# A change to a kernel

A Trainium2 kernel in raw Bass. Each change is traced through the code before it is run; then its result is given, and at the end why.

## The inputs

From the reference program:

~~~python
D_MODEL = 1024
BATCH = 1
SEQ = 256
DEPTH = 2
N_META = 16
GRID_W = 64
GLA_HEADS = 4
GLA_DK = 64
GLA_DV = 128
GLA_KEY = GLA_HEADS * GLA_DK
GLA_VAL = GLA_HEADS * GLA_DV
GLA_RANK = 16
GLA_TAU = 16.0
CHUNK = 64
ATT_HEADS = 8
ATT_KV_HEADS = 2
HEAD_DIM = 64
ATT_Q = ATT_HEADS * HEAD_DIM
ATT_KV = ATT_KV_HEADS * HEAD_DIM
Q_BLOCK = 128
ROPE_THETA = 10000.0
D_FF = 2816
EPS = 1e-6
IN_SIZES = (GLA_KEY, GLA_KEY, GLA_VAL, GLA_VAL, GLA_RANK, GLA_RANK,
            ATT_Q, ATT_KV, ATT_KV, D_MODEL, D_MODEL)
D_IN = sum(IN_SIZES)
SPLIT_POINTS = tuple(int(s) for s in np.cumsum(IN_SIZES)[:-1])
N_MIXERS = 2
N_CONV_LAYERS = (DEPTH + N_MIXERS - 1) // N_MIXERS
N_ATTN_LAYERS = DEPTH // N_MIXERS
CONV_WIDTH = 3
N_HEADS = 16
KV_LATENT = 128
N_IDX_HEADS = 8
IDX_DIM = 64
TOPK_MAX = 256
ATTN_IN_WIDTH = N_HEADS * KV_LATENT + KV_LATENT + N_IDX_HEADS * IDX_DIM + IDX_DIM + N_IDX_HEADS
N_BUCKETS = 32
MAX_DISTANCE = 128
N_GROUPS = 8
EXPERTS_PER_GROUP = 8
LN_EPS = 1e-5
def setup_inputs(seed=0):
    out = dict(first_inputs(seed))
    for name, value in second_inputs(seed + 1).items():
        if name != "x":
            out[name + "_2"] = value
    return out
def setup_inputs(seed=0):
    import zlib
    import numpy as np
    out = dict(_drawn_inputs(seed))
    spreads = {}
    factors = {'gla_gn': 3.408,
     'q_norm': 8.0,
     'k_norm': 8.0,
     'b_merge': 7.234,
     'kv_norm_g_2': 8.0,
     'kidx_ln_g_2': 6.977,
     'kidx_ln_b_2': 8.0,
     'router_bg_2': 8.0,
     'router_be_2': 8.0}
    for name, (base, spread) in spreads.items():
        noise = np.random.default_rng([zlib.crc32(name.encode()), seed]).standard_normal(out[name].shape)
        drawn = base * np.exp(spread * noise) if base else spread * noise
        out[name] = __import__('jax').numpy.asarray(drawn.astype(out[name].dtype))
    for name, factor in factors.items():
        out[name] = (out[name] * factor).astype(out[name].dtype)
    return out
~~~

## The kernel

This version passes the check below. Parts that the changes do not touch are left out, as marked.

~~~python
# ... lines 1 to 4 stand in the diff
ALU = mybir.AluOpType
ACT = mybir.ActivationFunctionType
AX = mybir.AxisListType
F32 = mybir.dt.float32
I32 = mybir.dt.int32
P = 128
D = 1024
KD = D // P
SEQ, META = 256, 16
# ... lines 14 to 21 left out
NH2 = 16
TOPK = 64
ALPHA = 4.0 ** 0.25
BIG = 1.0e30
# ... lines 26 to 34 stand in the diff
    def __init__(self):
        self.at, self.n = {}, 0
    def add(self, name, n):
        self.at[name] = (self.n, n)
# ... lines 39 to 41 left out
        return buf[0:rows, a:a + n]
def const_layout():
    c = Layout()
    for name, n in (("ident", 128), ("ones", 128), ("mean_d", 128), ("mean128", 128), ("mean64", 128),
# ... lines 46 to 52 stand in the diff
    s = Layout()
    for name, n in (("gains", 48), ("final", 8), ("gla_b", 8), ("gla_gn", 8), ("qn", 2), ("kn", 2),
                    ("bmerge", 32), ("convk", 24), ("kvg", 1), ("kig", 1), ("kib", 1), ("rb", 144),
                    ("ln1g", 16), ("ln1b", 16), ("ln2g", 16), ("ln2b", 16), ("rel", NH2), ("gla_w", 512)):
        s.add(name, n)
    return s
def constants():
    c = const_layout()
    out = np.zeros((P, c.n), np.float32)
    def put(name, v):
        a, n = c.at[name]
        v = np.asarray(v, np.float32)
        out[:v.shape[0], a:a + n] = v
    p = np.arange(P)
    put("ident", np.eye(P))
    put("ones", np.ones((P, P)))
# ... lines 69 to 78 left out
    put("before", p[:, None] < p[None])
    put("sum4", (p[:, None] % 32) == np.arange(32)[None])
    put("low", (p[:, None] % 64) <= np.arange(64)[None])
    put("high", (p[:, None] % 64) >= np.arange(64)[None])
    inv = np.float32(10000.0) ** (-np.arange(0, 32, 2, dtype=np.float32) / np.float32(32))
    tok = np.arange(SEQ)
# ... lines 85 to 92 left out
    rs = np.ones((P, T))
# ... lines 94 to 96 left out
    s = np.arange(SEQ)
    causal = (s[None, None] <= t[:, :, None]).astype(np.float32)
    put("causal", causal.reshape(P, 512))
    put("future", ((1 - causal) * np.float32(-BIG)).reshape(P, 512))
    dist = np.maximum(255 - np.arange(384), 0)
    f = np.maximum(dist, 1).astype(np.float32)
    large = 16 + (np.log(f / np.float32(16)) / np.float32(np.log(8.0)) * np.float32(16)).astype(np.int32)
# ... lines 104 to 116 stand in the diff
        self.eng, self.own, self.sent, self.seen, self.last = eng, own, {}, {}, None
    def done(self, ins, sem=None):
        sem = sem or self.own
        self.sent[sem] = self.sent.get(sem, 0) + 1
        ins.then_inc(sem, 1)
        self.last = (sem, self.sent[sem])
    def settle(self):
        self.eng.wait_ge(*self.last)
    def need(self, sem, k=1):
        self.seen[sem] = self.seen.get(sem, 0) + k
        self.eng.wait_ge(sem, self.seen[sem])
def weight_plan(w):
    plan = []
    def rows(src, a=None, b=None):
        v = src.rearrange("(k p) n -> p k n", p=P)
        return v if a is None else v[:, :, a:b]
    def cols(label, src, ranges):
        def view(buf):
# ... lines 135 to 137 left out
            for a, b in ranges:
                out.append((v[:, :, at:at + b - a], rows(src, a, b)))
                at += b - a
            return out
        plan.append((label, view))
    def ffn(l, j):
        for g in range(NF // 2):
            def up(buf, g=g):
# ... lines 146 to 148 left out
            plan.append((("up", l, j, g), up))
        for c in range(4):
            for h in range(2):
                def down(buf, c=c, h=h):
                    v = buf[:, 0:11 * 256].rearrange("p (k n) -> p k n", k=11)
                    return [(v, rows(w["ffn_w_down"][l, j][h * 11 * P:(h + 1) * 11 * P], c * 256, c * 256 + 256))]
                plan.append((("down", l, j, c, h), down))
    def tall(label, src, kk):
        def view(buf):
            return [(buf[:, 0:kk * D].rearrange("p (k n) -> p k n", k=kk), rows(src))]
        plan.append((label, view))
# ... lines 160 to 178 left out
    plan.append((("moe", 0), None))
# ... lines 180 to 184 left out
    for c in range(4):
# ... lines 186 to 188 left out
        plan.append((("d_out", c), view))
    plan.append((("moe", 1), None))
    return plan
ARENA_N = 24300
def build_model(nc, w, cst_dram, small_dram, h0_dram, table_dram, out_dram):
    CL, SL = const_layout(), small_layout()
    with ExitStack() as ctx:
        def sb(name, shape, dt=F32):
            return ctx.enter_context(nc.sbuf_tensor(name, shape, dt))
        def sem(name):
            return ctx.enter_context(nc.semaphore(name))
        CST, SM = sb("CST", [P, CL.n]), sb("SM", [P, SL.n])
        H = sb("H", [P, KD, T])
        XN = sb("XN", [P, KD, T])
# ... lines 203 to 209 stand in the diff
        X2, R2 = H[:, :, 0:SEQ], XN[:, :, 0:SEQ]
        def const(name, rows=P):
            return CL(CST, name, rows)
        def small(name, rows=P):
            return SL(SM, name, rows)
        class Arena:
            def __init__(self, start=0):
                self.n = start
# ... lines 218 to 225 left out
        bank_full = {e: [sem(f"bank{b}_full_{e}") for b in range(8)] for e in ("act", "dve")}
        bank_free = {e: [sem(f"bank{b}_free_{e}") for b in range(8)] for e in ("act", "dve")}
        act_step, dve_step = sem("act_step"), sem("dve_step")
        w_ready = [sem(f"w_ready{i}") for i in range(RING)]
        half_used = sem("down_half_used")
        x_at = {}
        loaded = sem("loaded")
        h_tile = sem("h_tile")
        sum_tile = sem("sum_tile")
        x_tile = sem("x_tile")
        sq_ready = sem("sq_ready")
        std_ready = sem("std_ready")
        xn_ready = sem("xn_ready")
        silu_ready = sem("silu_ready")
        hid_ready = sem("hid_ready")
        a2d, a2p = sem("act_result_for_dve"), sem("act_result_for_pe")
        d2a, d2p = sem("dve_result_for_act"), sem("dve_result_for_pe")
        rows_done = sem("products_from_other_rows_done")
        pv_done = sem("values_product_done")
# ... lines 245 to 258 stand in the diff
        for label, view in plan:
            if view is None:
                where[label], count[0] = (0, count[0] + 32, list(owner)), count[0] + 32
                n, owner = 0, [None] * RING
                continue
            s = n % RING
            n += 1
            count[s] += 16 * len(view(RING_B[s]))
            where[label] = (s, count[s], owner[s])
            owner[s] = label
        last_use = {}
# ... lines 270 to 286 left out
        CK, CKN, CKT, KX, KN2, WI = a(SEQ), a(SEQ), a(2, P), a(SEQ), a(SEQ), a(2, 8)
        QI, Q2, O2 = a(4, SEQ), a(NH2, SEQ), a(NH2, SEQ)
        SC, WK, MSK = a(2, SEQ), a(2, SEQ), a(2, SEQ)
# ... lines 290 to 305 stand in the diff
            held = {}
            def claim(b):
                if b in held:
                    st.need(bank_free[held.pop(b)][b])
            def products(b, reader, freer, groups):
                claim(b)
                for g in groups:
                    if g is None:
                        st.done(ins, rows_done)
                        st.settle()
                        continue
                    for i, (o, l, r) in enumerate(g):
                        ins = nc.tensor.matmul(o, l, r, start=(i == 0), stop=(i == len(g) - 1))
                st.done(ins, bank_full[reader][b])
                if freer:
                    held[b] = freer
            def turns(b, reader, freer, items):
                claim(b)
                for o, i in items:
                    n = i.shape[0]
                    ins = nc.tensor.transpose(o, i, const("ident", n)[:, 0:n])
# ... lines 327 to 329 left out
            def slot(label):
                s, ready, _ = where[label]
                pe.wait_ge(w_ready[s], ready)
                return RING_B[s]
            def used(label):
                last_use[label] = st.last
            def cols_of(label, n):
                return slot(label)[:, 0:KD * n].rearrange("p (k n) -> p k n", k=KD)
            def rows(x, n=T):
                return [x[:, k, 0:n] for k in range(KD)]
            def column_means(b, wgt, tiles, reader):
                claim(b)
                for k, x in enumerate(tiles):
                    st.need(sq_ready)
                    ins = nc.tensor.matmul(bank[b][:, 0:x.shape[1]], const(wgt), x, start=(k == 0),
# ... lines 345 to 348 left out
            def layer_norm(b):
                claim(b)
                for k in range(KD):
                    st.need(sum_tile)
                    ins = nc.tensor.matmul(bank[b][:, 0:SEQ], const("mean_d"), R2[:, k, :], start=(k == 0),
# ... lines 354 to 599 left out
            def attention():
# ... lines 601 to 630 left out
                for n in range(16):
                    t, h = n // 8, n % 8
                    hp = 64 * (h % 2)
                    products(n % 2, "act", "dve",
                             [[(bank[n % 2][:, 0:P * (t + 1)], QI[hp:hp + 64, h // 2, t * P:(t + 1) * P],
                                KN2[hp:hp + 64, 0:P * (t + 1)])]])
                for c in range(2, 4):
                    v = cols_of(("d_q", c), 512)
                    for m in range(4):
                        products(3 + m, "act", "act",
                                 [[(bank[3 + m][:, 0:SEQ], v[:, k, m * P:(m + 1) * P], x) for k, x in enumerate(xs)]])
# ... lines 642 to 645 left out
                def scores(n):
                    h, t = units[n]
                    products(n % 2, "dve", "dve",
# ... lines 649 to 678 left out
                for c in range(4):
                    v = slot(("d_out", c))[:, :].rearrange("p (k n) -> p k n", k=NH2)
                    for m in range(2):
                        b = 6 + m
                        products(b, "dve", "dve",
                                 [[(bank[b][:, 0:SEQ], v[:, q, m * P:(m + 1) * P], O2[:, q, :]) for q in range(NH2)]])
                    used(("d_out", c))
            def experts(l):
                s, ready, _ = where[("moe", l)]
                pe.wait_ge(w_ready[0], ready)
                products(0, "dve", "dve",
                         [[(bank[0][:, t * 72:(t + 1) * 72], X2[:, k, t * P:(t + 1) * P], RW[:, k, :])
                           for k in range(KD)] for t in range(2)])
                for q in range(4):
                    turns(4 + q, "act", "act",
                          [(bank[4 + q][:, kk * P:(kk + 1) * P],
                            X2[:, (q % 2) * 4 + kk, q // 2 * P:(q // 2 + 1) * P]) for kk in range(4)])
                st.need(d2p)
                B = bank[1]
                products(1, "dve", "dve",
                         [[(B[:, 0:64], const("before"), MA[:, 2, 0, :])],
# ... lines 700 to 706 stand in the diff
                             [[(bank[(3, 0)[q]][:, i * P:(i + 1) * P], const("ones"), DG[:, 4 * q + i, :])]
                              for i in range(4)])
# ... lines 709 to 778 stand in the diff
                for b in range(4):
                    claim(b)
                for k in range(KD):
# ... lines 782 to 799 left out
        def _(act):
            st = Steps(act, act_step)
            A = nc.scalar.activation
            def mark(s):
                st.settle()
                st.done(act.nop(), s)
            def copy(out, b, view, s=None):
                st.need(bank_full["act"][b])
                st.done(A(out, view, ACT.Copy), s or bank_free["act"][b])
            def squares(first=False):
                for k in range(KD):
                    if not first:
                        st.need(h_tile)
                    st.done(A(SQ[:, k, :], H[:, k, :], ACT.Square), sq_ready)
            def deviation(out, b, eps, n, s):
                st.need(bank_full["act"][b])
                st.done(A(out, bank[b][:, 0:n], ACT.Sqrt, bias=const(eps)), s)
            def rms_norm(first=False):
                squares(first)
                deviation(RS[:, :], 7, "eps_rms", T, std_ready)
            def layer_norm(b):
                st.need(d2a)
                for k in range(KD):
                    st.done(A(SQ[:, k, 0:SEQ], R2[:, k, :], ACT.Square), sq_ready)
                deviation(RS[:, 0:SEQ], b + 1, "eps_ln", SEQ, std_ready)
            def ffn(first=False):
                rms_norm(first)
# ... lines 827 to 901 left out
            def convolution():
                for k in range(KD):
# ... lines 904 to 907 left out
                    st.done(A(CV_C[:, k % 2, :], bank[b][:, 0:SEQ], ACT.Copy), bank_free["act"][b])
                    mark(a2d)
                st.need(d2a, 2)
            def attention():
                st.need(d2a)
                st.done(A(SQ[:, 0, 0:SEQ], CK, ACT.Square), a2p)
# ... lines 914 to 916 left out
                st.done(A(SQ[:, 1, 0:SEQ], KX, ACT.Square), a2p)
                deviation(SQ[:, 0, 0:SEQ], 0, "eps_rms", SEQ, a2d)
                deviation(SQ[:, 1, 0:SEQ], 1, "eps_ln", SEQ, a2d)
# ... lines 920 to 922 left out
                for n in range(16):
                    ns = P * (n // 8 + 1)
                    st.need(bank_full["act"][n % 2])
                    st.done(A(RL[:, n % 2, 0:ns], bank[n % 2][:, 0:ns], ACT.Relu, scale=0.125), a2d)
# ... lines 927 to 929 left out
                for n in range(len(units) + 3):
                    if n < len(units):
# ... lines 932 to 934 left out
                        st.done(A(PR2[:, n % 2, 0:ns], LG2[:, n % 2, 0:ns], ACT.Exp,
# ... lines 936 to 943 left out
            def experts(l):
                for q in range(4):
                    copy(XTOK[:, q // 2, (q % 2) * 512:(q % 2) * 512 + 512], 4 + q, bank[4 + q][:, :])
                for x in (E8, G8[:, 0:2, 0:1]):
                    st.need(d2a)
                    st.done(A(x, x, ACT.Exp), a2d)
                for q, b in ((0, 3), (1, 0)):
# ... lines 951 to 977 stand in the diff
            bias_rows()
            for l in range(2):
                ffn(first=(l == 0))
# ... lines 981 to 992 left out
        def _(dve):
            st = Steps(dve, dve_step)
            v = nc.vector
            TT, TS, STT = v.tensor_tensor, v.tensor_scalar, v.scalar_tensor_tensor
            def mark(s):
                st.settle()
                st.done(dve.nop(), s)
            def then(ins, s=None):
                st.done(ins, s)
                st.settle()
# ... lines 1003 to 1006 left out
            def normed(gain, at, out, s, n=T):
                st.need(std_ready)
                then(v.reciprocal(RS[:, 0:n], RS[:, 0:n]))
                for k in range(KD):
                    st.done(STT(out[:, k, 0:n], H[:, k, 0:n], small(gain)[:, at + k:at + k + 1], RS[:, 0:n],
                                ALU.mult, ALU.mult), s)
            def layer_norm(b, gain, bias, i):
# ... lines 1014 to 1019 left out
                for k in range(KD):
                    at = i * KD + k
                    st.done(TS(X2[:, k, :], R2[:, k, :], small(gain)[:, at:at + 1], small(bias)[:, at:at + 1],
                               ALU.mult, ALU.add), x_tile)
            def sum_from(b, k):
                st.need(bank_full["dve"][b])
                st.done(STT(R2[:, k, :], X2[:, k, :], ALPHA, bank[b][:, 0:SEQ], ALU.mult, ALU.add), sum_tile)
# ... lines 1027 to 1040 left out
            def mixer(l):
# ... lines 1042 to 1089 left out
                for n in range(len(units) + 2):
# ... lines 1091 to 1101 left out
                    if n >= 2:
# ... lines 1103 to 1105 left out
                        src = bank[b][:, 0:256].rearrange("p (a b) -> p a b", a=2)
# ... lines 1107 to 1121 left out
                for s in range(4):
                    for d in range(2):
# ... lines 1124 to 1126 left out
                        src = bank[b][:, q * 256:q * 256 + 256]
# ... lines 1128 to 1179 left out
            def attention():
# ... lines 1181 to 1207 left out
                for t in range(2):
                    ns = P * (t + 1)
                    sc, wk = SC[:, t, 0:ns], WK[:, t, 0:ns]
                    for r in range(TOPK // 8):
                        src = sc if r == 0 else wk
# ... lines 1213 to 1220 left out
                for n in range(len(units) + 1):
# ... lines 1222 to 1231 left out
                    if n >= 1:
# ... lines 1233 to 1236 left out
                        st.done(TS(PR2[:, m % 2, 0:ns], PR2[:, m % 2, 0:ns], ST2[:, s, 3:4], None, ALU.mult), d2p)
                for k in range(KD):
                    sum_from(6 + k % 2, k)
            def first_best(x, best, out, scr):
                then(v.tensor_reduce(best, x, AX.X, ALU.max))
                then(TT(scr, x, best.to_broadcast([P, 2, 8]), ALU.is_ge))
                then(TT(scr, scr, bcast(const("rev8"), 2), ALU.mult))
                then(v.tensor_reduce(G8[:, 0:2, 1:2], scr, AX.X, ALU.max))
                then(TT(out, scr, G8[:, 0:2, 1:2].to_broadcast([P, 2, 8]), ALU.is_equal))
            def experts(l):
# ... lines 1247 to 1254 left out
                then(TT(LG, bank[0][:, 0:144].rearrange("p (a b) -> p a b", a=2), bcast(rb, 2), ALU.add),
# ... lines 1256 to 1258 left out
                for t in range(2):
# ... lines 1260 to 1262 left out
                    then(v.tensor_reduce(ES[:, t, :].unsqueeze(2), TMP[:, t, :].rearrange("p (g e) -> p e g", g=8),
                                         AX.X, ALU.add))
                first_best(ES, v1, OH[:, 0], SCR8)
                then(STT(ES, OH[:, 0], -BIG, ES, ALU.mult, ALU.add))
                first_best(ES, v2, OH[:, 1], SCR8)
                st.need(a2d)
                then(v.tensor_reduce(gsum, E8, AX.X, ALU.add))
# ... lines 1270 to 1272 left out
                then(TS(pay1, exv, 1.0, None, ALU.add))
# ... lines 1274 to 1280 left out
                st.done(TT(MA[:, 2], MA[:, 0], MA[:, 1], ALU.add), d2p)
                st.need(bank_full["dve"][1])
                then(TT(CMP, inner(bank[1][:, 128:192], 8), bcast(const("steps8"), 64), ALU.is_gt))
                then(v.tensor_reduce(CNT[:, 0, :].unsqueeze(2), CMP, AX.X, ALU.add))
                then(v.tensor_tensor_scan(CNT[:, 1, :], const("one"), CNT[:, 0, :], 0.0, ALU.mult, ALU.add))
                then(TT(CNT[:, 3, :], CNT[:, 1, :], const("ident")[:, 0:64], ALU.mult))
# ... lines 1287 to 1294 stand in the diff
                    then(v.tensor_reduce(slots[:, 2 * a_:2 * a_ + 2], TMP, AX.X, ALU.add))
                for i in range(8):
# ... lines 1297 to 1349 stand in the diff
            bias_rows()
            for l in range(2):
                ffn(l, 0)
# ... lines 1353 to 1366 left out
        def _(pool):
# ... lines 1368 to 1373 left out
            for h in range(0, NH2, 4):
                for t, dst in ((0, BIAS0), (1, BIAS1)):
                    n = P * (t + 1)
                    src = table_dram[h:h + 4, 0:P * 512].rearrange("h (p x) -> p h x", x=512)
                    pool.dma_start(dst[:, h:h + 4, :], src[:, :, 255 - P * t:255 - P * t + n]).then_inc(tbl_r, 16)
        @block.sync
        def _(sp):
# ... lines 1381 to 1418 stand in the diff
                for dst, src in view(RING_B[s]):
                    sp.dma_start(dst, src).then_inc(w_ready[s], 16)
            sp.wait_ge(x_tile, x_at["end"])
            sp.dma_start(out_dram, X2).then_inc(stored, 16)
            sp.wait_ge(stored, 16)
BIG_INPUTS = ["ffn_w_gate", "ffn_w_up", "ffn_w_down", "w_in", "w_pa", "w_pb", "w_out", "conv_w_in_2", "conv_w_out_2",
              "attn_w_in_2", "attn_w_out_2", "router_wg_2", "router_we_2", "exp_w1_2", "exp_w3_2", "exp_w2_2"]
def pack_smalls(x):
    s = small_layout()
    out = np.zeros((P, s.n), np.float32)
    def put(name, v):
        a, n = s.at[name]
        out[:v.shape[0], a:a + n] = v
# ... lines 1432 to 1434 left out
        return np.concatenate([v, v], axis=-1).T
# ... lines 1436 to 1448 left out
    for name in ("ln1g", "ln1b", "ln2g", "ln2b"):
        put(name, tiles(x[f"{name[:3]}_{name[3]}_2"]))
    put("rel", x["rel_bias_2"])
    a, _ = s.at["gla_w"]
# ... lines 1453 to 1456 left out
def kernel(**inputs):
    import concourse.bacc as bacc
    from concourse.bass_utils import run_bass_kernel_spmd
# ... lines 1460 to 1472 left out
~~~

## The check

Each version is built for the chip and then run in the instruction-level simulator with its race detector on. The run must end, and the outputs must be finite and agree with the reference within bounds. A version can fail by a data race, a semaphore race, a deadlock, NaN or inf, wrong values, a read of memory that it has not written, or a refusal by the build. The simulator fills memory that was never written with NaN and refuses most reads of bytes that still belong to an earlier tile.

## Change 1, to the kernel above

~~~diff
--- before.py
+++ after.py
@@ -1,4 +1,5 @@
 from contextlib import ExitStack
+from types import SimpleNamespace
 import numpy as np
 import concourse.bass as bass
 from concourse import mybir
@@ -26,9 +27,10 @@
 LOWEST = -3.0e38
 NE = 64
 SLOTS = 32
-NBLK = 80
+MORE = 16
+NBLK = NE + MORE
 GROUP = 4
-NG = NBLK // GROUP
+NG0, NG = NE // GROUP, NBLK // GROUP
 RING = 4
 SLOT = 4096
 class Layout:
@@ -46,7 +48,7 @@
                     ("swap", 128), ("before", 128), ("sum4", 32), ("low", 64), ("high", 64),
                     ("cos", T), ("sin", T), ("cosq", T), ("sinq", T), ("restart", T),
                     ("causal", 512), ("future", 512), ("onehot", 384), ("rev8", 8), ("steps8", 8), ("iota", 128),
-                    ("row32", 1), ("eps_rms", 1), ("eps_ln", 1), ("one", 64), ("blocks", NBLK)):
+                    ("row32", 1), ("eps_rms", 1), ("eps_ln", 1), ("one", 64), ("blocks", MORE), ("first", NE), ("late", NE), ("groups", 4)):
         c.add(name, n)
     return c
 def small_layout():
@@ -104,13 +106,16 @@
     bucket = np.where(dist < 16, dist, np.minimum(large, 31))
     put("onehot", bucket[None] == np.arange(32)[:, None])
     put("rev8", np.tile(8 - np.arange(8), (P, 1)))
-    put("steps8", np.tile(SLOTS * np.arange(8), (P, 1)))
+    put("steps8", np.tile(SLOTS * np.arange(1, 9), (P, 1)))
     put("iota", np.tile(np.arange(128), (P, 1)))
     put("row32", (p % 32)[:, None])
     put("eps_rms", np.full((P, 1), EPS_RMS))
     put("eps_ln", np.full((P, 1), EPS_LN))
     put("one", np.ones((P, 64)))
-    put("blocks", np.tile(np.arange(NBLK), (P, 1)))
+    put("blocks", np.tile(np.arange(MORE), (P, 1)))
+    put("first", np.tile(SLOTS * np.arange(NE), (P, 1)))
+    put("late", np.tile(SLOTS * (NE - 1 - np.arange(NE)), (P, 1)))
+    put("groups", np.tile(GROUP * np.arange(MORE // GROUP), (P, 1)))
     return out
 class Steps:
     def __init__(self, eng, own):
@@ -203,7 +208,7 @@
         SQ = sb("SQ", [P, KD, T])
         RS = sb("RS", [P, T])
         RW = sb("RW", [P, KD, 72])
-        IDS = sb("IDS", [1, NBLK], I32)
+        IDS = sb("IDS", [1, MORE + 1], I32)
         RING_B = [sb(f"wring{i}", [P, SLOT]) for i in range(RING)]
         ARENA = sb("ARENA", [P, ARENA_N])
         bank = [ctx.enter_context(nc.psum_tensor(f"bank{i}", [P, 512], F32)) for i in range(8)]
@@ -245,14 +250,16 @@
         gla_ready = sem("decayed_keys_ready")
         tbl_row, tbl_w, tbl_r = sem("bias_row_ready"), sem("bias_table_written"), sem("bias_table_read")
         ids_ready = sem("ids_ready")
-        m_w13 = [sem(f"moe_w13_ready{i}") for i in range(GROUP)]
-        m_w2 = [sem(f"moe_w2_ready{i}") for i in range(GROUP)]
-        m_sel, m_g_full, m_xg = sem("moe_select_ready"), sem("moe_gather_full"), sem("moe_gathered")
-        m_up, m_hs, m_t, m_sg, m_ht = (sem("moe_up_full"), sem("moe_up_copied"), sem("moe_turned"),
-                                       sem("moe_silu_ready"), sem("moe_hidden_ready"))
-        m_y, m_ys, m_put, m_added = (sem("moe_down_full"), sem("moe_down_copied"), sem("moe_put_ready"),
-                                     sem("moe_added"))
-        m_ps, m_ss = sem("moe_put_step"), sem("moe_select_step")
+        M = []
+        for l in range(2):
+            M.append(SimpleNamespace(
+                w13=[sem(f"moe{l}_w13_ready{i}") for i in range(GROUP)],
+                w2=[sem(f"moe{l}_w2_ready{i}") for i in range(GROUP)],
+                **{k: sem(f"moe{l}_{name}") for k, name in (
+                    ("sel", "select_ready"), ("g_full", "gather_full"), ("xg", "gathered"), ("up", "up_full"),
+                    ("hs", "up_copied"), ("t", "turned"), ("sg", "silu_ready"), ("ht", "hidden_ready"),
+                    ("y", "down_full"), ("ys", "down_copied"), ("put", "put_ready"), ("added", "added"),
+                    ("ps", "put_step"), ("ss", "select_step"))}))
         stored = sem("stored")
         plan = weight_plan(w)
         where, count, owner, n = {}, [0] * RING, [None] * RING, 0
@@ -290,16 +297,25 @@
         BIAS0, BIAS1 = a(NH2, P), a(NH2, SEQ)
         RL, LG2, PR2, PT2, M8, ST2 = a(2, SEQ), a(2, SEQ), a(2, SEQ), a(2, 2, P), a(8), a(8, 4)
         a = Arena()
-        W2B = a(GROUP, 2048)
         XTOK, XG, HS, YS, SGM, HT, PUT, PUT2 = a(2, D), a(KD, P), a(512), a(512), a(64), a(64), a(2, SEQ), a(SEQ)
         LG, E8, G8, OHG, ES, OH = a(2, 72), a(2, 8), a(8, 2), a(2, 8), a(2, 8), a(2, 2, 8)
         TMP, MA, RK, CMP, CNT, SLT = a(2, 64), a(3, 2, 64), a(2, 64), a(64, 8), a(5, 64), a(8, 2)
-        DG, ROWS, GS, PC, SLC, CMB = a(8, P), a(4, SEQ), a(2, P), a(GROUP), a(4), a(NBLK)
+        DG, ROWS, GS, PC, SLC, CMB = a(8, P), a(4, SEQ), a(2, P), a(GROUP), a(4), a(MORE)
         YT, SCR8 = a(2, D), a(2, 8)
+        W2B = a(GROUP, 2048)
         block = ctx.enter_context(nc.Block())
         def atleast(eng, s, value):
             if not isinstance(value, int) or value > 0:
                 eng.wait_ge(s, value)
+        def own_and_more(eng, l, group):
+            with eng.Fori(1, NG0) as i:
+                group(i)
+            eng.wait_ge(ids_ready, l + 1)
+            n = eng.value_load(IDS[0:1, MORE:MORE + 1], min_val=NG0, max_val=NG)
+            with eng.Fori(NG0, NG) as i:
+                with eng.If(i < n):
+                    group(i)
+            return n
         @block.tensor
         def _(pe):
             st = Steps(pe, None)
@@ -700,7 +716,7 @@
                           [(B[:, 64:128], const("ones"), MA[:, 2, 0, :]), (B[:, 64:128], const("before"), MA[:, 2, 1, :])],
                           [(B[:, 128:192], const("ones"), MA[:, 2, 0, :]), (B[:, 128:192], const("ones"), MA[:, 2, 1, :])]])
                 st.need(d2p)
-                products(2, "dve", "dve", [[(bank[2][:, 0:NBLK], const("ones", 64), CMB[0:64, :])]])
+                products(2, "dve", "dve", [[(bank[2][:, 0:MORE], const("ones", 64), CMB[0:64, :])]])
                 st.need(d2p)
                 for q in range(2):
                     products((3, 0)[q], "act", "act",
@@ -709,70 +725,69 @@
                 for b in list(held):
                     claim(b)
                 UP, TURN, DOWN, GATHER = bank[4], bank[5], bank[6], bank[7]
-                base, gbase = NBLK * l, NG * l
+                m = M[l]
                 def gather(i):
-                    pe.wait_ge(m_sel, (NG + 1) * l + i + 1)
+                    pe.wait_ge(m.sel, i + 1)
                     for half in range(2):
-                        atleast(pe, m_xg, 2 * (gbase + i) + half)
+                        atleast(pe, m.xg, 2 * i + half)
                         for kk in range(4):
                             k = 4 * half + kk
                             for t in range(2):
                                 ins = nc.tensor.matmul(GATHER[:, kk * P:(kk + 1) * P], XTOK[:, t, k * P:(k + 1) * P],
                                                        GS[:, t, :], start=(t == 0), stop=(t == 1))
-                        ins.then_inc(m_g_full, 1)
-                    pe.wait_ge(m_xg, 2 * (gbase + i) + 2)
+                        ins.then_inc(m.g_full, 1)
+                    pe.wait_ge(m.xg, 2 * i + 2)
                 def down(b, u, i):
-                    pe.wait_ge(m_ht, base + b + 1)
-                    pe.wait_ge(m_w2[u], 16 * (gbase + i + 1))
-                    atleast(pe, m_ys, base + b)
+                    pe.wait_ge(m.ht, b + 1)
+                    pe.wait_ge(m.w2[u], 16 * (i + 1))
+                    atleast(pe, m.ys, b)
                     w2 = W2B[:, u, :].rearrange("p (k n) -> p k n", k=2)
                     for q in range(4):
                         dh, c = q // 2, q % 2
                         ins = nc.tensor.matmul(DOWN[32 * q:32 * q + 32, :], HT[:, c * 32:c * 32 + 32],
                                                w2[:, c, dh * 512:dh * 512 + 512], start=True, stop=True,
                                                tile_position=(0, 32 * q))
-                    ins.then_inc(m_y, 1)
+                    ins.then_inc(m.y, 1)
                 def put(b, u, first, last):
-                    pe.wait_ge(m_ys, base + b + 1)
-                    pe.wait_ge(m_put, base + b + 1)
+                    pe.wait_ge(m.ys, b + 1)
+                    pe.wait_ge(m.put, b + 1)
                     for t in range(2):
                         for dh in range(2):
                             ins = nc.tensor.matmul(bank[2 * t + dh][:, :], PUT[64 * dh:64 * dh + 64, u % 2, t * P:(t + 1) * P],
                                                    YS[64 * dh:64 * dh + 64, :], start=first, stop=last,
                                                    skip_group_check=True)
-                    ins.then_inc(m_added, 1)
+                    ins.then_inc(m.added, 1)
                 def group(i):
                     peeled = isinstance(i, int)
                     gather(i)
                     for u in range(GROUP):
                         b = GROUP * i + u
-                        pe.wait_ge(m_w13[u], 32 * (gbase + i + 1))
-                        atleast(pe, m_hs, base + b)
+                        pe.wait_ge(m.w13[u], 32 * (i + 1))
+                        atleast(pe, m.hs, b)
                         v = RING_B[u][:, :].rearrange("p (k n) -> p k n", k=KD)
                         for k in range(KD):
                             q = k % 4
                             ins = nc.tensor.matmul(UP[32 * q:32 * q + 32, :], XG[:, k, u * 32:u * 32 + 32], v[:, k, :],
                                                    start=(k < 4), stop=(k >= 4), tile_position=(0, 32 * q))
-                        ins.then_inc(m_up, 1)
+                        ins.then_inc(m.up, 1)
                         if not (peeled and u == 0):
                             down(b - 1, (u - 1) % GROUP, i if u else i - 1)
-                        pe.wait_ge(m_hs, base + b + 1)
-                        atleast(pe, m_ht, base + b)
+                        pe.wait_ge(m.hs, b + 1)
+                        atleast(pe, m.ht, b)
                         for f in range(4):
                             ins = nc.tensor.matmul(TURN[:, f * 32:f * 32 + 32], HS[:, f * P:(f + 1) * P], const("sum4"),
                                                    start=True, stop=True)
-                        ins.then_inc(m_t, 1)
+                        ins.then_inc(m.t, 1)
                         if not (peeled and u == 0):
                             put(b - 1, (u - 1) % GROUP, peeled and u == 1, False)
                 group(0)
-                with pe.Fori(1, NG) as i:
-                    group(i)
-                down(NBLK - 1, GROUP - 1, NG - 1)
-                pe.wait_ge(m_ys, base + NBLK)
-                pe.wait_ge(m_put, base + NBLK)
+                n = own_and_more(pe, l, group)
+                down(GROUP * n - 1, GROUP - 1, n - 1)
+                pe.wait_ge(m.ys, GROUP * n)
+                pe.wait_ge(m.put, GROUP * n)
                 for b in range(4):
                     t, dh = b // 2, b % 2
-                    ins = nc.tensor.matmul(bank[b][:, :], PUT[64 * dh:64 * dh + 64, (NBLK - 1) % 2, t * P:(t + 1) * P],
+                    ins = nc.tensor.matmul(bank[b][:, :], PUT[64 * dh:64 * dh + 64, (GROUP - 1) % 2, t * P:(t + 1) * P],
                                            YS[64 * dh:64 * dh + 64, :], start=False, stop=True, skip_group_check=True)
                     st.done(ins, bank_full["act"][b])
                     held[b] = "act"
@@ -951,27 +966,25 @@
                     copy(ROWS[:, 2 * q:2 * q + 2, :], b, bank[b][:, :].rearrange("p (a b) -> p a b", a=2))
                 mark(a2d)
                 UP, TURN, DOWN = bank[4], bank[5], bank[6]
-                base, added = NBLK * l, (NBLK - 1) * l
+                m = M[l]
                 def rows_out(b):
-                    act.wait_ge(m_y, base + b + 1)
-                    atleast(act, m_added, added + b)
-                    A(YS[:, :], DOWN[:, :], ACT.Copy).then_inc(m_ys, 1)
+                    act.wait_ge(m.y, b + 1)
+                    atleast(act, m.added, b)
+                    A(YS[:, :], DOWN[:, :], ACT.Copy).then_inc(m.ys, 1)
                 def group(i):
                     peeled = isinstance(i, int)
                     for u in range(GROUP):
                         b = GROUP * i + u
-                        act.wait_ge(m_up, base + b + 1)
-                        atleast(act, m_t, base + b)
-                        A(HS[:, :], UP[:, :], ACT.Copy).then_inc(m_hs, 1)
+                        act.wait_ge(m.up, b + 1)
+                        atleast(act, m.t, b)
+                        A(HS[:, :], UP[:, :], ACT.Copy).then_inc(m.hs, 1)
                         if not (peeled and u == 0):
                             rows_out(b - 1)
-                        act.wait_ge(m_t, base + b + 1)
-                        atleast(act, m_ht, base + b)
-                        A(SGM[:, :], TURN[:, 0:64], ACT.Silu).then_inc(m_sg, 1)
+                        act.wait_ge(m.t, b + 1)
+                        atleast(act, m.ht, b)
+                        A(SGM[:, :], TURN[:, 0:64], ACT.Silu).then_inc(m.sg, 1)
                 group(0)
-                with act.Fori(1, NG) as i:
-                    group(i)
-                rows_out(NBLK - 1)
+                rows_out(GROUP * own_and_more(act, l, group) - 1)
                 for b in range(4):
                     copy(YT[:, b // 2, b % 2 * 512:b % 2 * 512 + 512], b, bank[b][:, :])
             act.wait_ge(loaded, 48)
@@ -1287,8 +1300,14 @@
                 then(v.tensor_reduce(CNT[:, 4, 0:1], CNT[:, 3, :], AX.X, ALU.add))
                 st.done(TS(CMB[0:64, :], const("blocks", 64), CNT[0:64, 4, 0:1], None, ALU.is_ge), d2p)
                 then(TT(CNT[:, 2, :], CNT[:, 1, :], CNT[:, 0, :], ALU.subtract))
+                then(STT(CNT[:, 2, :], CNT[:, 2, :], float(SLOTS), const("late"), ALU.mult, ALU.add))
                 for t in range(2):
-                    then(STT(RK[:, t, :], CNT[:, 2, :], float(SLOTS), bank[1][:, t * 64:t * 64 + 64], ALU.mult, ALU.add))
+                    rank = bank[1][:, t * 64:t * 64 + 64]
+                    then(STT(RK[:, t, :], rank, float(SLOTS), CNT[:, 2, :], ALU.is_ge, ALU.mult))
+                    then(TT(RK[:, t, :], RK[:, t, :], rank, ALU.add))
+                    then(TT(RK[:, t, :], RK[:, t, :], const("first"), ALU.add))
+                then(TS(CNT[:, 4, 4:8], const("groups"), CNT[:, 1, NE - 1:NE], None, ALU.is_lt))
+                then(v.tensor_reduce(CNT[:, 4, 8:9], CNT[:, 4, 4:8], AX.X, ALU.add))
                 mark(bank_free["dve"][1])
                 for a_ in range(2):
                     then(TT(TMP, MA[:, a_], RK, ALU.mult))
@@ -1297,53 +1316,52 @@
                     x = (slots[:, 0:2], slots[:, 2:4], pay1, pay2)[i // 2][:, i % 2, :]
                     st.done(TS(DG[:, i, :], const("ident"), x, None, ALU.mult), d2p if i == 7 else None)
                 st.need(bank_full["dve"][2])
-                st.done(TS(IDS[0:1, :], bank[2][0:1, 0:NBLK], float(NE - 1), None, ALU.min), ids_ready)
+                st.done(TS(IDS[0:1, 0:MORE], bank[2][0:1, 0:MORE], float(NE - 1), None, ALU.min))
+                st.done(TS(IDS[0:1, MORE:MORE + 1], CNT[0:1, 4, 8:9], float(NG0), None, ALU.add), ids_ready)
+                st.settle()
                 mark(bank_free["dve"][2])
                 then(v.tensor_copy(SLC.unsqueeze(2), slots))
                 for u in range(GROUP):
                     then(TS(PC[:, u:u + 1], const("row32"), float(SLOTS * u), None, ALU.add))
                 st.need(a2d)
                 TURN, GATHER = bank[5], bank[7]
-                base, gbase, added = NBLK * l, NG * l, (NBLK - 1) * l
-                step0 = (3 + 4 * NG) * l
+                m = M[l]
                 def select(i, done_before):
-                    atleast(dve, m_ss, done_before)
-                    atleast(dve, m_g_full, 2 * (gbase + i))
+                    atleast(dve, m.ss, done_before)
+                    atleast(dve, m.g_full, 2 * i)
                     for t in range(2):
-                        TS(GS[:, t, :], const("iota"), SLC[:, t:t + 1], None, ALU.is_equal).then_inc(m_ss, 1)
-                    dve.wait_ge(m_ss, done_before + 2)
+                        TS(GS[:, t, :], const("iota"), SLC[:, t:t + 1], None, ALU.is_equal).then_inc(m.ss, 1)
+                    dve.wait_ge(m.ss, done_before + 2)
                     for t in range(2):
                         ins = STT(GS[:, t, :], const("iota"), SLC[:, 2 + t:3 + t], GS[:, t, :], ALU.is_equal, ALU.add)
-                    ins.then_inc(m_sel, 1)
-                    dve.wait_ge(m_sel, (NG + 1) * l + i + 1)
-                    TS(SLC, SLC, float(-GROUP * SLOTS), None, ALU.add).then_inc(m_ss, 1)
-                select(0, step0)
+                    ins.then_inc(m.sel, 1)
+                    dve.wait_ge(m.sel, i + 1)
+                    TS(SLC, SLC, float(-GROUP * SLOTS), None, ALU.add).then_inc(m.ss, 1)
+                select(0, 0)
                 def group(i):
                     for half in range(2):
-                        dve.wait_ge(m_g_full, 2 * (gbase + i) + half + 1)
+                        dve.wait_ge(m.g_full, 2 * i + half + 1)
                         if half == 0:
-                            atleast(dve, m_up, base + GROUP * i)
+                            atleast(dve, m.up, GROUP * i)
                         v.tensor_copy(XG[:, 4 * half:4 * half + 4, :],
-                                      GATHER[:, :].rearrange("p (a b) -> p a b", a=4)).then_inc(m_xg, 1)
-                    select(i + 1, step0 + 3 + 4 * i)
+                                      GATHER[:, :].rearrange("p (a b) -> p a b", a=4)).then_inc(m.xg, 1)
+                    select(i + 1, 3 + 4 * i)
                     for u in range(GROUP):
                         b = GROUP * i + u
-                        bb = base + b
-                        atleast(dve, m_added, added + b - 1)
+                        atleast(dve, m.added, b - 1)
                         o = PUT[:, u % 2, :]
-                        STT(o, ROWS[:, 0, :], PC[:, u:u + 1], ROWS[:, 2, :], ALU.is_equal, ALU.mult).then_inc(m_ps, 1)
-                        atleast(dve, m_put, bb)
-                        STT(PUT2, ROWS[:, 1, :], PC[:, u:u + 1], ROWS[:, 3, :], ALU.is_equal, ALU.mult).then_inc(m_ps, 1)
-                        dve.wait_ge(m_ps, 2 * bb + 2)
-                        TT(o, o, PUT2, ALU.add).then_inc(m_put, 1)
-                        dve.wait_ge(m_sg, bb + 1)
-                        atleast(dve, m_y, bb)
-                        TT(HT, SGM, TURN[:, 64:128], ALU.mult).then_inc(m_ht, 1)
-                    dve.wait_ge(m_put, base + GROUP * i + GROUP)
-                    TS(PC, PC, float(GROUP * SLOTS), None, ALU.add).then_inc(m_ss, 1)
+                        STT(o, ROWS[:, 0, :], PC[:, u:u + 1], ROWS[:, 2, :], ALU.is_equal, ALU.mult).then_inc(m.ps, 1)
+                        atleast(dve, m.put, b)
+                        STT(PUT2, ROWS[:, 1, :], PC[:, u:u + 1], ROWS[:, 3, :], ALU.is_equal, ALU.mult).then_inc(m.ps, 1)
+                        dve.wait_ge(m.ps, 2 * b + 2)
+                        TT(o, o, PUT2, ALU.add).then_inc(m.put, 1)
+                        dve.wait_ge(m.sg, b + 1)
+                        atleast(dve, m.y, b)
+                        TT(HT, SGM, TURN[:, 64:128], ALU.mult).then_inc(m.ht, 1)
+                    dve.wait_ge(m.put, GROUP * i + GROUP)
+                    TS(PC, PC, float(GROUP * SLOTS), None, ALU.add).then_inc(m.ss, 1)
                 group(0)
-                with dve.Fori(1, NG) as i:
-                    group(i)
+                own_and_more(dve, l, group)
                 for k in range(KD):
                     sum_from(4 + k % 4, k)
             dve.wait_ge(loaded, 48)
@@ -1381,38 +1399,48 @@
             sp.dma_start(CST[:, :], cst_dram).then_inc(loaded, 16)
             sp.dma_start(SM[:, :], small_dram).then_inc(loaded, 16)
             sp.dma_start(H[:, :, :], h0_dram).then_inc(loaded, 16)
-            def expert_weights(l, i):
-                w1, w3, w2 = (w[f"exp_w{m}_2"][l] for m in (1, 3, 2))
-                peeled = isinstance(i, int)
+            def load_w13(l, u, e):
+                v = RING_B[u][:, :].rearrange("p (k m n) -> p k m n", k=KD, m=2)
+                for j, name in enumerate(("exp_w1_2", "exp_w3_2")):
+                    sp.dma_start(v[:, :, j, :], w[name][l][bass.ds(e, 1)].rearrange("o (k p) n -> p (o k) n", p=P)
+                                 ).then_inc(M[l].w13[u], 16)
+            def load_w2(l, u, e):
+                sp.dma_start(W2B[:, u, :].rearrange("p (k n) -> p k n", k=2),
+                             w["exp_w2_2"][l][bass.ds(e, 1)].rearrange("o (k p) n -> p (o k) n", p=P)
+                             ).then_inc(M[l].w2[u], 16)
+            def expert_weights(l, i, own):
                 for u in range(GROUP):
-                    b = NBLK * l + GROUP * i + u
-                    e = sp.value_load(IDS[0:1, bass.ds(GROUP * i + u, 1)], min_val=0, max_val=NE - 1)
-                    if not peeled:
-                        sp.wait_ge(m_up, b - GROUP + 1)
-                    v = RING_B[u][:, :].rearrange("p (k m n) -> p k m n", k=KD, m=2)
-                    for m, src in enumerate((w1, w3)):
-                        sp.dma_start(v[:, :, m, :], src[bass.ds(e, 1)].rearrange("o (k p) n -> p (o k) n", p=P)
-                                     ).then_inc(m_w13[u], 16)
-                    if not peeled:
-                        sp.wait_ge(m_y, b - GROUP + 1)
-                    sp.dma_start(W2B[:, u, :].rearrange("p (k n) -> p k n", k=2),
-                                 w2[bass.ds(e, 1)].rearrange("o (k p) n -> p (o k) n", p=P)).then_inc(m_w2[u], 16)
+                    b = GROUP * i + u
+                    e = b if own else sp.value_load(IDS[0:1, bass.ds(b - NE, 1)], min_val=0, max_val=NE - 1)
+                    sp.wait_ge(M[l].up, b - GROUP + 1)
+                    load_w13(l, u, e)
+                    sp.wait_ge(M[l].y, b - GROUP + 1)
+                    load_w2(l, u, e)
             done_moe = 0
             for label, view in plan:
                 s, _, before = where[label]
                 if view is None:
                     l = label[1]
-                    for x in before:
-                        sp.wait_ge(*last_use[x])
                     sp.dma_start(RW[:, :, 0:8], w["router_wg_2"][l].rearrange("(k p) n -> p k n", p=P)
                                  ).then_inc(w_ready[0], 16)
                     sp.dma_start(RW[:, :, 8:72], w["router_we_2"][l].rearrange("(k p) n -> p k n", p=P)
                                  ).then_inc(w_ready[0], 16)
+                    first = {where[x][0]: x for x in before}
+                    for u in range(GROUP):
+                        sp.wait_ge(*last_use[first[u]])
+                        load_w13(l, u, u)
+                    if l == 0:
+                        sp.wait_ge(*last_use["down", 1, 1, 3, 1])
+                    for u in range(GROUP):
+                        load_w2(l, u, u)
+                    with sp.Fori(1, NG0) as i:
+                        expert_weights(l, i, own=True)
                     sp.wait_ge(ids_ready, l + 1)
-                    expert_weights(l, 0)
-                    with sp.Fori(1, NG) as i:
-                        expert_weights(l, i)
-                    sp.wait_ge(m_y, NBLK * (l + 1))
+                    n = sp.value_load(IDS[0:1, MORE:MORE + 1], min_val=NG0, max_val=NG)
+                    with sp.Fori(NG0, NG) as i:
+                        with sp.If(i < n):
+                            expert_weights(l, i, own=False)
+                    sp.wait_ge(M[l].y, GROUP * n)
                     continue
                 if before is not None:
                     sp.wait_ge(*last_use[before])
~~~

### Trace

Step 1. Hunks in order.
- Constants: NBLK = 64 + MORE, NG0 = 16, NG = 20. `blocks` shrinks to 16 columns; `first`, `late`, `groups` are new; `steps8` becomes 32..256.
- IDS becomes [1, 17], entry 16 holding the group count.
- The expert semaphores become one set per layer, `M[l]`. W2B moves to the end of the expert arena and CMB shrinks.
- `own_and_more`: a loop over groups 1..15, then a guarded loop over 16..19.
- PE, act and dve: bases dropped, final block at 4n - 1.
- dve: new slot arithmetic and the new IDS entry.
- sync: RW loads first, then per-slot waits, early loads of experts 0..3, the own loop, the guarded loop.

Step 2. Space. CST: 640 + 256 + 160 + 1360 + 1024 + 384 + 16 + 128 + 67 + 148 = 4183 columns, 16732 bytes. SM is 871 columns, 3484 bytes. H, XN and SQ take 26112, RS 1088, RW 2304, IDS 68, the ring 65536, ARENA 97200. The sum is 212524 bytes against about 208 KiB. The old sum was 212504. With 32-byte padding the new one is 212560, so it fits. The expert arena's extent falls by 64 columns. Semaphores grow by 22, and the printed ones stay below the 256 on the core, of which some are reserved.

Step 3. Are the slots right? `CNT[:, 0]` counts thresholds 32, 64, ..., 256 below an expert's count, hence the blocks beyond its first. With 512 assignments an extra block needs at least 33 in its expert, so the total is at most 15, within 16. A rank below 32 gets rank + 32e. A rank of 32 or more gets rank + 32e + 32·excl + 32(63 - e) = rank + 2016 + 32·excl; rank 32 with excl 0 is 2048, block 64. In `STT(RK[:, t, :], rank, float(SLOTS), CNT[:, 2, :], ALU.is_ge, ALU.mult)` only `rank` is in PSUM, and each following TT also has at most one PSUM input. The arithmetic holds.

Step 4. IDS. `CMB` summed over 64 experts gives the number of experts whose cumulative extra count is at most j, which is the owner of extra block j; unused columns clamp to 63. Entry 16 is 16 + the number of {0, 4, 8, 12} below the total, at most 20. The first IDS write carries only `dve_step`, the second `ids_ready`; VectorE is a strict FIFO, and the `DG` writes publish eight results by the eighth's increment in the same manner. All four readers wait for `ids_ready` at l + 1 before loading.

Step 5. Loop counts, per layer from zero. Block 0: PE increments up to 1, act hs to 1, PE t to 1, act sg to 1, dve ht to 1. Group 1, u = 0, b = 4: PE waits w13[0] >= 64; sync has given 32 from the early load and 32 from trip i = 1, issued after `up >= 1`. Select: ss is 3 after `select(0, 0)`; group 0 selects at 3, reaching 6, then PC makes 7; group 1 passes 3 + 4 = 7. Agreement. Last trip with n = 17: blocks 64..67; PE closes with down(67), w2[3] >= 16·17, given by one load, 15 trips and one guarded trip. act's `rows_out(67)` needs added >= 67, and puts 0..66 supply 67. The final PUT index (GROUP - 1) % 2 = 1 matches block 67. With n = 16 the same counts end at 63. No cycle appears: sync's waits are on blocks four earlier.

Step 6. W2B early. Does the load overwrite live arena bytes? For layer 1 the four `wait_ge(*last_use[first[u]])` precede every `load_w2`, and the owners are the four `d_out` labels, so PE has finished all reads of O2, hence everything feeding it. For layer 0 the four owners include the last label before the experts. The convolution arena lines are left out; nothing printed contradicts the order. The pool's wait before writing BIAS0 is left out too, but the expert arena covered that range before as well.

Step 7. RW moved ahead of the waits. The old code ran `for x in before: sp.wait_ge(*last_use[x])`, then the two RW loads. Now both RW loads come first, each with `.then_inc(w_ready[0], 16)`. The bytes of RW itself are safe: in layer 0 no earlier reader is printed, and in layer 1 sync has waited for `M[0].y`, after PE's router matmuls.

Step 8. The semaphore is another matter. `w_ready[0]` is also ring slot 0's semaphore, and `where[label] = (s, count[s], owner[s])` gives the last slot-0 label some value c. `slot` has PE do `pe.wait_ge(w_ready[s], ready)` with c. Its loads raise the semaphore from c - 16k to c; the RW loads raise it by 32 more. What orders PE's wait at c before the RW increments?

Step 9. Follow sync. It issues the slot-0 label, say a `d_out` piece. Up to three further labels follow, each preceded by `sp.wait_ge(*last_use[before])` for a label four places back, one that PE used before this slot-0 label. None of those waits shows that PE has passed the wait at c. The removed loop did, through `last_use` of slot 0's owner. Its replacement `sp.wait_ge(*last_use[first[u]])` stands after the RW loads.

Step 10. Does the queue order it? All these DMAs are issued by sync. The Trainium skill's DMA page says completion is not FIFO per issuing engine, and that two in-flight DMAs sharing one semaphore can let a wait pass before the first has fully landed. Example for a one-DMA label: from c - 16, eight increments of the label's load and eight of RW's reach c, and PE reads half-loaded weights in RING_B[0]. The hazard stands in both layers, at slot 0's last label before each expert stage. PE's later wait at c + 32 is sound, as it needs all of them.

Step 11. Remaining places. `load_w13` is preceded by its slot's last use. `M[l].w13[u]` gets two DMAs per trip and a full-count wait, and the next trip waits for `up`, so no mixing occurs there. `w2[u]` is spaced by `y` in the same way.

Step 12. Weighing. The arithmetic, counts and space agree. The fault is the shared `w_ready[0]`: the wait at c can be met by RW's increments, and no printed wait prevents it. It exists on the program's structure in layer 0, before any expert runs. A data race on RING_B[0] is its consequence and ranks second. The forecast is a semaphore race; the doubt is whether the detector treats sync's DMAs as ordered.

Verdict before the run: it fails with a semaphore race (chance of passing: 20 in 100).

### Result

The version failed with a semaphore race.

~~~text
SemaphoreRace: SP (I-11540) increments semaphore 134:w_ready0 from 704 to 720 and is not ordered after PE (I-4696)'s wait for it >= 704, which can be met by SP (I-11529) (incremented it to 672), SP (I-11530) (incremented it to 688), SP (I-11531) (incremented it to 704) and also by SP (I-11530) (incremented it to 688), SP (I-11531) (incremented it to 704) and this update: on hardware the wait may pass after either.
~~~

## Trying a fix

Steps 8 to 10 found it. PE (I-4696) waits for `w_ready0` at 704, the trace's c; SP (I-11540), likely the first RW load, raises 704 to 720 unordered after that wait. SP must wait for slot 0's last use before both RW loads; four waits are unnecessary.

~~~diff
--- before.py
+++ after.py
@@ -1422,9 +1422,10 @@
                 if view is None:
                     l = label[1]
+                    first = {where[x][0]: x for x in before}
+                    sp.wait_ge(*last_use[first[0]])
                     sp.dma_start(RW[:, :, 0:8], w["router_wg_2"][l].rearrange("(k p) n -> p k n", p=P)
                                  ).then_inc(w_ready[0], 16)
                     sp.dma_start(RW[:, :, 8:72], w["router_we_2"][l].rearrange("(k p) n -> p k n", p=P)
                                  ).then_inc(w_ready[0], 16)
-                    first = {where[x][0]: x for x in before}
                     for u in range(GROUP):
                         sp.wait_ge(*last_use[first[u]])
~~~

PE records slot 0's last use after its wait on `w_ready[0]`, so both RW increments become ordered after that wait, in both layers. Counts and space stay as they were, and the new wait names work that PE does before the router, so no cycle arises. The remaining risk is a fault hidden so far: the early W2B loads against left-out arena lines, or the guarded loops. The structure favours a pass. Chance of passing: 77 in 100.

The patched version ran through, but was refused by a rule of the check.

~~~text
negative_wait: it waits on a semaphore against a negative constant, or a register that may be negative, for which a chip waits for ever: leave such a wait out: ['Activation_tmp_7746', 'Activation_tmp_8197', 'PE_tmp_5403', 'PE_tmp_6701']
~~~

### A second try, on top of the first

The first fault is gone: the version ran through. A refusal that it hid shows, naming one register per layer on Activation and on PE. Both final calls pass block `GROUP * n - 1`, with `n` from a load. Then `atleast(pe, m.ys, b)` and `atleast(act, m.added, b)` wait at 4n - 1, which is -1 at n = 0; likely the rule disregards `min_val`. VectorE and SP wait at no such value. Both waits are also redundant. PE's preceding `put(b - 1)` already waited for `m.ys` at b. PE issues that put, with its `m.added` increment, before `down(b)`, so `m.y` at b + 1 implies `m.added` at b. The same holds inside the loops. A repair can keep these orders without a wait at 4n - 1; dropping both lines does so.

~~~diff
--- before.py
+++ after.py
@@ -741,5 +741,4 @@
                     pe.wait_ge(m.ht, b + 1)
                     pe.wait_ge(m.w2[u], 16 * (i + 1))
-                    atleast(pe, m.ys, b)
                     w2 = W2B[:, u, :].rearrange("p (k n) -> p k n", k=2)
                     for q in range(4):
@@ -970,5 +969,4 @@
                 def rows_out(b):
                     act.wait_ge(m.y, b + 1)
-                    atleast(act, m.added, b)
                     A(YS[:, :], DOWN[:, :], ACT.Copy).then_inc(m.ys, 1)
                 def group(i):
~~~

No wait at 4n - 1 remains; the remaining final waits are at 4n or 16n, never negative. DOWN stays guarded by the preceding put's wait on `m.ys`, and YS by PE's order from `put(b - 1)` to `down(b)`. The risk is that the race detector might not carry PE's order of completion from the put's read of YS to the increment of `m.y`, though each put already publishes four matmuls through its last. A pass is likely. Chance of passing: 88 in 100.

The patched version passed the check.

The run confirms that both messages are gone; the patched version was not run on a chip. The patch cures the race by moving both RW loads behind slot 0's last use, and gives up that part of their earliness, while the waits for the other slots stay later. Try 1's "SP must wait for slot 0's last use" is too strong: a semaphore of RW's own would also do, and so would a wait of SP for the full count of slot 0's last loads, since an increment ordered after the increments that a wait counted is safe too. The two deletions of try 2 cure no fault that a chip would meet: the deleted waits asked for 4n - 1, which is at least 63, and the orders they gave remain, so they only quiet the check. Neither deletion was tested alone.

## Why change 1 failed

The Trainium skill's page "DMA: Bandwidth & Descriptors" gives the rule: when two DMAs in flight share one semaphore, a wait can pass before the first has fully landed. Before the change, `for x in before: sp.wait_ge(*last_use[x])` stood ahead of the RW loads and protected these lines. On a chip PE could otherwise read a partly loaded `RING_B[0]` (not run).

The second rule is the check's own: a wait's value may not be a register that could be negative. The change brought it in by replacing the constant last block with one computed from the loaded `n`. The value written to `IDS` is at least `NG0`, so a chip would not have met a negative wait here. A wait whose order other waits and one engine's program order already give can be left out.

The trace in hindsight. Steps 7 to 10 decided the first fault. Step 10's one-DMA label was an example; the message lists three increments, and names one pair of PE wait and SP increment.

Step 5 counted the final waits rightly but did not ask whether the check could know that `n` is at least 16; the second refusal came from there.

Step 6 rested on left-out convolution and pool lines. The patched version keeps the early W2B loads and passed, so the check found no race in them.

To carry over. When a change moves a DMA ahead of waits, check whether its completion semaphore also counts other loads, and whether a removed or later wait was what ordered its increment after an earlier wait on that semaphore, or after the increments which that wait counts. When it turns a constant count into a loaded one, check each wait value that subtracts from it.
